# A change to a kernel

A Trainium2 kernel in raw Bass. Each change is traced through the code before it is run; then its result is given, and at the end why.

## The inputs

From the reference program:

~~~python
D_MODEL = 1024
BATCH = 1
SEQ = 512
DEPTH = 2
CHUNK = 64
N_META = 16
SSM_GROUP = 16
SSM_GROUPS = D_MODEL // SSM_GROUP
SSM_STATE = 64
SSM_DT_MIN = 1e-3
SSM_DT_MAX = 1e-1
N_HEADS = 16
N_KV_HEADS = 4
HEAD_DIM = 64
Q_PER_KV = N_HEADS // N_KV_HEADS
WINDOW = 128
WINDOW_CHUNKS = WINDOW // CHUNK
QKV_DIM = (N_HEADS + 2 * N_KV_HEADS) * HEAD_DIM
D_FF = -(-8 * D_MODEL // (3 * 256)) * 256
RMS_EPS = 1e-5
NEG_INF = -1e30
kernel_name = "interleaved_s5_swa_sink_hybrid"
_drawn_inputs = setup_inputs
def setup_inputs(seed: int = 0) -> dict:
    key = jax.random.key(seed)
    ks = jax.random.split(key, 24)
    n_ssm = (DEPTH + 1) // 2
    n_att = DEPTH // 2
    f32 = jnp.float32
    nrm = lambda k, shape, s: jax.random.normal(k, shape, f32) * s
    n_idx = jnp.arange(SSM_STATE, dtype=f32)
    return {
        "x": nrm(ks[0], (BATCH, SEQ, D_MODEL), 1.0),
        "meta_tokens": nrm(ks[1], (N_META, D_MODEL), 1.0),
        "ln_mix": 1.0 + nrm(ks[2], (DEPTH, D_MODEL), 0.02),
        "ln_ffn": 1.0 + nrm(ks[3], (DEPTH, D_MODEL), 0.02),
        "ssm_lam_re": -0.5 + nrm(ks[4], (n_ssm, SSM_GROUPS, SSM_STATE), 0.01),
        "ssm_lam_im": math.pi * n_idx[None, None, :] + nrm(ks[5], (n_ssm, SSM_GROUPS, SSM_STATE), 0.01),
        "ssm_log_dt": jax.random.uniform(ks[6], (n_ssm, SSM_GROUPS), f32,
                                         minval=math.log(SSM_DT_MIN), maxval=math.log(SSM_DT_MAX)),
        "ssm_b_re": nrm(ks[7], (n_ssm, SSM_GROUPS, SSM_STATE, SSM_GROUP), (2 * SSM_GROUP) ** -0.5),
        "ssm_b_im": nrm(ks[8], (n_ssm, SSM_GROUPS, SSM_STATE, SSM_GROUP), (2 * SSM_GROUP) ** -0.5),
        "ssm_c_re": nrm(ks[9], (n_ssm, SSM_GROUPS, SSM_GROUP, SSM_STATE), SSM_STATE ** -0.5),
        "ssm_c_im": nrm(ks[10], (n_ssm, SSM_GROUPS, SSM_GROUP, SSM_STATE), SSM_STATE ** -0.5),
        "ssm_d": nrm(ks[11], (n_ssm, D_MODEL), 1.0),
        "ssm_w_glu_a": nrm(ks[12], (n_ssm, D_MODEL, D_MODEL), D_MODEL ** -0.5),
        "ssm_w_glu_b": nrm(ks[13], (n_ssm, D_MODEL, D_MODEL), D_MODEL ** -0.5),
        "attn_w_qkv": nrm(ks[14], (n_att, D_MODEL, QKV_DIM), D_MODEL ** -0.5),
        "attn_b_qkv": nrm(ks[15], (n_att, QKV_DIM), 0.02),
        "attn_sinks": nrm(ks[16], (n_att, N_HEADS), 0.5),
        "attn_w_o": nrm(ks[17], (n_att, N_HEADS * HEAD_DIM, D_MODEL), (N_HEADS * HEAD_DIM) ** -0.5),
        "attn_b_o": nrm(ks[18], (n_att, D_MODEL), 0.02),
        "ffn_w_gate": nrm(ks[19], (DEPTH, D_MODEL, D_FF), D_MODEL ** -0.5),
        "ffn_w_up": nrm(ks[20], (DEPTH, D_MODEL, D_FF), D_MODEL ** -0.5),
        "ffn_w_down": nrm(ks[21], (DEPTH, D_FF, D_MODEL), D_FF ** -0.5),
        "ln_f": 1.0 + nrm(ks[22], (D_MODEL,), 0.02),
    }
def setup_inputs(seed=0):
    import zlib
    import numpy as np
    out = dict(_drawn_inputs(seed))
    spreads = {}
    factors = {'ln_mix': 5.061,
     'ln_ffn': 2.93,
     'ssm_lam_re': 64.0,
     'attn_b_qkv': 2.863,
     'attn_sinks': 64.0,
     'attn_b_o': 19.821,
     'ln_f': 7.964}
    for name, (base, spread) in spreads.items():
        noise = np.random.default_rng([zlib.crc32(name.encode()), seed]).standard_normal(out[name].shape)
        drawn = base * np.exp(spread * noise) if base else spread * noise
        out[name] = __import__('jax').numpy.asarray(drawn.astype(out[name].dtype))
    for name, factor in factors.items():
        out[name] = (out[name] * factor).astype(out[name].dtype)
    return out
~~~

## The kernel

This version passes the check below. Parts that the changes do not touch are left out, as marked.

~~~python
import math
from contextlib import ExitStack
import concourse.bass as bass
from concourse import mybir
F32 = mybir.dt.float32
F32R = mybir.dt.float32r
ALU = mybir.AluOpType
ACT = mybir.ActivationFunctionType
AX_X = mybir.AxisListType.X
P = 128
D = 1024
KB = D // P
SEQ, META = 512, 16
L = SEQ + META
HALF = L // 2
EPS = 1e-5
# ... lines 17 to 21 left out
BATCHES = 8
TA = 8
PB = PAIRS // BATCHES
# ... lines 25 to 34 left out
BLOCKS = SEQ // QB
BAND = 2 * CHUNK
WIN = META + BAND
WINDOWS = SEQ // CHUNK - 1
HALVES = ((0, 0), (0, 1), (1, 0), (1, 1))
ROWS = 32
STEPS = KV_HEADS * BLOCKS
GLU_EARLY = 6
# ... lines 43 to 50 stand in the diff
FF = -(-8 * D // (3 * 256)) * 256
FB = FF // P
DOWN_TILES = ((0, 6), (6, 6), (12, 5), (17, 5))
QUAD_GLU, N_GLU = 0, 4
QUAD_UP = (4, 28)
N_UP = FB // 2
QUAD_DOWN = (QUAD_UP[0] + N_UP, QUAD_UP[1] + N_UP)
N_DOWN = 4
QUAD_KV = QUAD_DOWN[0] + 2 * N_DOWN
# ... lines 60 to 66 left out
def trunk(nc, x, meta_tokens, ln_mix, ln_ffn, lam_re, lam_im, log_dt, b_re, b_im, c_re, c_im,
          ssm_d, w_glu_a, w_glu_b, w_qkv, b_qkv, sinks, w_o, b_o, w_gate, w_up, w_down, ln_f, out):
    ctx = ExitStack()
    with ctx:
# ... lines 71 to 77 left out
        residual = sb("residual", [P, KB, L])
# ... lines 79 to 95 left out
        ones = sb("ones", [P, P])
# ... lines 97 to 101 left out
        mean_sq = sb("mean_sq", [P, 8])
        rstd = sb("rstd", [P, 8])
        banks = ctx.enter_context(nc.psum_tensor("banks", [P, 8, 512], F32))
        y_dram = nc.dram_tensor("y_dram", (BATCHES, T, GROUP, GB, C), F32, kind="Internal").ap()
        k_dram = nc.dram_tensor("k_dram", (BATCHES, PB, 2, GROUP, 2 * T - 1, GROUP), F32, kind="Internal").ap()
# ... lines 107 to 121 left out
        gate = sb("gate", [P, 2, L])
        prod = sb("prod", [P, 2, L])
        square = sb("square", [P, L])
        sq_sum = sb("sq_sum", [P, L])
        rstd_row = sb("rstd_row", [P, L])
        diag = sb("diag", [P, L])
        tokens = ExitStack()
        xt = sb("xt", [C, T, D], scope=tokens)
        tokens.close()
# ... lines 131 to 196 left out
        scaled = sb("scaled", [P, KB, L], scope=last_input)
# ... lines 198 to 209 left out
        w_rounded, w_split, w_used = sem("w_rounded"), sem("w_split"), sem("w_used")
        gate_ready, gate_scaled, pre_ready = sem("gate_ready"), sem("gate_scaled"), sem("pre_ready")
        up_taken, added, a_rounded, a_split = sem("up_taken"), sem("added"), sem("a_rounded"), sem("a_split")
        squared, sq_added = sem("squared"), sem("sq_added")
        mean_summed, mean_taken, rstd_ready = sem("mean_summed"), sem("mean_taken"), sem("rstd_ready")
# ... lines 215 to 235 left out
        scaled_ready, out_tr, out_left, out_right = sem("scaled_ready"), sem("out_tr"), sem("out_left"), sem("out_right")
        half_summed, part_added = sem("half_summed"), sem("part_added")
# ... lines 238 to 240 left out
        def half_tokens(h):
            return slice(META + h * SEQ // 2, META + (h + 1) * SEQ // 2)
# ... lines 243 to 246 left out
        def parts_of(n):
            return [(0, FIRST, 512 - FIRST), (FIRST, L - FIRST, 0)] if n == L else [(META, SEQ, 0)]
        def bank_view(first, n):
            if n != L:
                return banks[:, first, 0:SEQ]
            return banks[:, first:first + 2, :].rearrange("p b c -> p (b c)")[:, 512 - FIRST:512 - FIRST + L]
        def tokens_of(ap, n):
            return ap if n == L else ap[:, META:L]
        def layer_rows(full, short, m, n):
            return rows(full, m, 0, L) if n == L else rows(short, m, 0, SEQ)
        def cols(ap, n):
            return ap.rearrange("p (h c) -> p h c", h=2) if n == L else ap[:, META:L]
        def norm_tiles(n):
            return (88, 6, 0) if n == L else (128, 4, META)
        def rows(ap, m, a=0, e=L):
            return ap[:, m, a:e] if isinstance(m, int) else ap[:, bass.ds(m, 1), a:e].rearrange("p o c -> p (o c)")
        def gain_of(name, m):
            return vecs[:, VEC[name] + m:VEC[name] + m + 1] if isinstance(m, int) else vecs[:, bass.ds(m + VEC[name], 1)]
# ... lines 265 to 276 left out
        def _(sp):
            def load_tile(quad, tile, src, rows=KB, wait=True):
                if wait:
                    sp.wait_ge(w_split, 4 * quad + 2 * tile - 2)
                sp.dma_start(raw[:, tile, 0:rows, :], src).then_inc(raw_loaded[tile], 16)
            def by_rows(w):
                return w.rearrange("(k p) n -> p k n", p=P)
            def place_lags(b):
                sp.wait_ge(k_copied, b + 1)
                sp.dma_start(k_dram[b, :, :, :, T - 1:, :].rearrange("r j q t c -> (r j q) (t c)"),
                             k_lag[:, b % 2].rearrange("p t c -> p (t c)")).then_inc(k_stored, 16)
                if b == 0:
                    sp.wait_ge(zeros_stored, 16)
                if b >= 2:
                    sp.wait_ge(y_ready, b - 1)
                sp.wait_ge(k_stored, 16 * (b + 1))
                for s in range(T):
                    sp.dma_start(
                        k_toep[(T - 1 - s) * GROUP:(T - s) * GROUP, b % 2],
                        k_dram[b, :, :, :, T - 1 - s:2 * T - 1 - s, :].rearrange("r j q t c -> q (r j) (t c)"),
                    ).then_inc(toep_placed, 16)
# ... lines 298 to 302 left out
            for i, (k, w) in enumerate((("b_re", b_re), ("b_im", b_im))):
                sp.dma_start(braw[k][:], w.rearrange("o (r j) n q -> (o r) (j n q)", j=2)).then_inc(bc_loaded[i], 16)
            for i in range(4):
                if i == 2:
                    for n, (k, w) in enumerate((("c_re", c_re), ("c_im", c_im))):
# ... lines 308 to 310 left out
                sp.dma_start(xt[META // T:C, 2 * i:2 * i + 2, :], xv[:, 2 * i:2 * i + 2, :]).then_inc(x_loaded[i], 16)
                sp.dma_start(xt[0:META // T, 2 * i:2 * i + 2, :], mv[:, 2 * i:2 * i + 2, :]).then_inc(x_loaded[i], 16)
# ... lines 313 to 317 left out
                sp.dma_start(d_diag[j * GROUP:(j + 1) * GROUP],
                             ssm_d.rearrange("o (r j q) -> o j r q", j=2, q=GROUP)[:, j].to_broadcast([GROUP, PAIRS, GROUP])).then_inc(consts_loaded, 16)
            sp.dma_start(sink_row[:], sinks[0:1, :].to_broadcast([P, HEADS])).then_inc(consts_loaded, 16)
            for name, v, n in (("ln_ffn0", ln_ffn[0], KB), ("ln_mix1", ln_mix[1], KB), ("ln_ffn1", ln_ffn[1], KB),
                               ("ln_f", ln_f, KB), ("b_o", b_o[0], KB), ("b_qkv", b_qkv[0], 12)):
                sp.dma_start(vecs_row[VEC[name]:VEC[name] + n, :], v.rearrange("(k p) -> k p", p=P)).then_inc(consts_loaded, 16)
# ... lines 324 to 334 stand in the diff
                        sp.wait_ge(gt_split, b - 1)
                        for g in range(GB // 2, GB):
                            sp.dma_start(y_feat[g * GROUP:(g + 1) * GROUP, b % 2],
                                         y_dram[b, :, :, g, :].rearrange("s q c -> q s c")).then_inc(y_placed[b % 2], 16)
                load_tile(i, 0, by_rows(w_glu_b[0])[:, :, 2 * P * i:2 * P * (i + 1)], wait=i > 0)
                load_tile(i, 1, by_rows(w_glu_a[0])[:, :, 2 * P * i:2 * P * (i + 1)], wait=i > 0)
            def load_ffn(layer):
                with sp.Fori(0, N_UP, 1) as i:
                    load_tile(QUAD_UP[layer] + i, 0, by_rows(w_gate[layer])[:, :, bass.ds(i * (2 * P), 2 * P)])
                    load_tile(QUAD_UP[layer] + i, 1, by_rows(w_up[layer])[:, :, bass.ds(i * (2 * P), 2 * P)])
                with sp.Fori(0, N_DOWN, 1) as i:
                    for t, (k0, nk) in enumerate(DOWN_TILES):
                        load_tile(QUAD_DOWN[layer] + 2 * i + t // 2, t % 2,
                                  by_rows(w_down[layer])[:, k0:k0 + nk, bass.ds(i * (2 * P), 2 * P)], rows=nk)
# ... lines 349 to 368 left out
        def _(pool):
# ... lines 370 to 374 left out
            nc.gpsimd.memset(ones[:], 1.0)
# ... lines 376 to 388 left out
            nc.gpsimd.tensor_tensor(rstd[0:C, 0:T], mean_sq[0:C, 0:T], neg_half[0:C, 0:T], ALU.pow).then_inc(rstd0, 1)
            def turns(b):
# ... lines 391 to 402 left out
                nc.gpsimd.tensor_tensor(grid, grid, cross.rearrange("p n a f -> p n (a f)"), ALU.add).then_inc(turn_ready, 1)
            def reads(b):
# ... lines 405 to 415 left out
                nc.gpsimd.tensor_tensor(flat_table, flat_table, cross.rearrange("p n t q -> p n (t q)"), ALU.add).then_inc(read_ready, 1)
# ... lines 417 to 428 left out
            def norm(index, n):
                tt, nt, _ = norm_tiles(n)
                pool.wait_ge(mean_taken, index + 1)
                nc.gpsimd.tensor_tensor(rstd[0:tt, 0:nt], mean_sq[0:tt, 0:nt], neg_half[0:tt, 0:nt],
                                        ALU.pow).then_inc(rstd_ready, 1)
            def feed_forward(layer, n, it0):
                a, e = (0, L) if n == L else (META, L)
                with pool.Fori(0, N_UP, 1) as i:
                    for j in range(2):
                        pool.wait_ge(gate_ready, 2 * i + (2 * it0 + j + 1))
                        nc.gpsimd.tensor_tensor(gate[:, j, a:e], gate[:, j, a:e], rstd_row[:, a:e], ALU.mult).then_inc(gate_scaled, 1)
# ... lines 440 to 442 left out
            pool.wait_ge(w_used, 4 * QUAD_KV)
# ... lines 444 to 446 left out
            for h in range(2):
                pool.wait_ge(mean_taken, 3 + h + 1)
# ... lines 449 to 451 left out
        def _(act):
            def round_weights(quad, off, wait=2, high=w_high):
                quad, off = quad + off // 4, off % 4
                slot, j = off // 2, off % 2
                act.wait_ge(raw_loaded[slot], 16 * (quad + 1))
                if wait:
                    act.wait_ge(w_used, 4 * quad + off + 1 - wait)
# ... lines 459 to 462 left out
            def squares(s):
# ... lines 464 to 466 left out
                nc.scalar.activation(banks[0:C, 6:8, :], xt[:, s, :].rearrange("c (h n) -> c h n", h=2), ACT.Square, accum_out=mean_sq[0:C, s:s + 1]).then_inc(x_squared, 1)
# ... lines 468 to 585 left out
            for b in range(BATCHES - 1):
# ... lines 587 to 591 left out
                if 1 <= b < BATCHES - 2:
                    read_starts(b + 2)
                    lags(b + 1)
                elif b == BATCHES - 2:
# ... lines 596 to 598 left out
                if b + 2 < BATCHES:
                    side(b + 2)
                    front(b + 2)
                if b == BATCHES - 4:
                    round_weights(QUAD_GLU, 0, wait=0)
                if b + 2 == BATCHES - 1:
                    lags(BATCHES - 1)
            for b in range(BATCHES - 2, BATCHES):
                gelu(b)
                store_outputs(b)
                if b == BATCHES - 1:
# ... lines 610 to 612 left out
                if b == BATCHES - 2:
                    round_input(b - 1)
            round_weights(QUAD_GLU, 3, wait=0, high=g_high)
            round_input(BATCHES - 1)
            def updated(k, m, n, gain):
                act.wait_ge(added, k + 1)
                act.wait_ge(sq_added, k)
                a, e = (0, L) if n == L else (META, L)
                if gain != "ln_f":
                    x_m = rows(x1_high, m, 0, SEQ) if gain == "ln_ffn1" else rows(x_high, m, a, e)
                    nc.scalar.mul(x_m, rows(residual, m, a, e), gain_of(gain, m)).then_inc(x_rounded, 1)
                nc.scalar.activation(square[:, a:e], rows(residual, m, a, e), ACT.Square).then_inc(squared, 1)
            def gated(quad, it, func, n):
                for j in range(2):
                    act.wait_ge(w_used, 4 * quad + j + 1)
                    if it > 0:
                        act.wait_ge(up_taken, 2 * it - 1 + j)
                    nc.scalar.activation(tokens_of(gate[:, j], n), bank_view(2 * j, n), func).then_inc(gate_ready, 1)
                    if it > 0:
                        round_weights(quad, 2 + j)
                for j in range(2):
                    round_weights(quad, 4 + j, wait=2 if it > 0 else 4)
            for i in range(N_GLU):
                gated(QUAD_GLU + i, i, ACT.Sigmoid, L)
                for j in range(2):
                    updated(2 * i + j, 2 * i + j, L, "ln_ffn0")
# ... lines 639 to 641 left out
            def feed_forward(layer, n, it0, adds0, index, gain):
                a, e = (0, L) if n == L else (META, L)
                def up(i, first=False):
                    quad = QUAD_UP[layer] + i
                    for j in range(2):
                        round_weights(quad, 2 + j)
                        if first and j == 0:
                            spread_norm(index, n)
                        act.wait_ge(pre_ready, 2 * i + (2 * N_UP * layer + j + 1))
                        nc.scalar.activation(gate[:, j, a:e], gate[:, j, a:e], ACT.Silu).then_inc(gate_ready, 1)
                    for j in range(2):
                        round_weights(quad, 4 + j)
                        act.wait_ge(up_taken, 2 * i + (2 * it0 + j + 1))
                        nc.scalar.copy(layer_rows(a_high, a1_high, 2 * i + j, n), prod[:, j, a:e]).then_inc(a_rounded, 1)
                def down(i, last):
                    quad = QUAD_DOWN[layer] + 2 * i
                    for off in range(6):
                        round_weights(quad, 2 + off)
                    for j in range(2):
                        if not last:
                            round_weights(quad, 8 + j)
                        updated(2 * i + (adds0 + j), 2 * i + j, n, gain)
                up(0, first=True)
                with act.Fori(1, N_UP, 1) as i:
                    up(i)
                if layer == 0:
                    with act.Fori(0, N_DOWN, 1) as i:
                        down(i, False)
                else:
                    with act.Fori(0, N_DOWN - 1, 1) as i:
# ... lines 672 to 684 stand in the diff
                if off == 0:
                    spread_norm(1, L)
                act.wait_ge(kv_scaled, off + 1)
                dst = k_t[:, off, 0, :] if off < 2 else v_t[:, off - 2, :]
                first = VEC["b_qkv"] + HEADS * HD // P + off
                nc.scalar.activation(dst, (gate if off < 2 else prod)[:, off % 2, :], ACT.Identity,
                                     bias=vecs[:, first:first + 1]).then_inc(kv_ready, 1)
            def query_block(i):
# ... lines 693 to 696 left out
                nc.scalar.activation(q_t[:, kv % 2, j, :], gate[:, j, 0:SEQ], ACT.Identity, scale=SCALE,
                                     bias=q_bias[:, i:i + 1]).then_inc(q_ready, 1)
            def exponentials(s):
                b = s % BLOCKS
                act.wait_ge(shifted, s + 1)
                for h, c in HALVES:
                    w = META + CHUNK if b == 0 and c == 0 else WIN
# ... lines 704 to 722 left out
            for h in range(2):
                ins = nc.scalar.copy(v_meta[h * ROWS:h * ROWS + META, :], banks[h * ROWS:h * ROWS + META, 2, 0:KV_HEADS * HD])
# ... lines 725 to 738 left out
            for m in range(KB):
                round_weights(QUAD_WO, 2 + m)
                updated(2 * KB + m, m, SEQ, "ln_ffn1")
            feed_forward(1, SEQ, N_GLU + N_UP, 3 * KB, 2, "ln_f")
            for j in range(4):
                act.wait_ge(rstd_ready, 4 + j // 2)
                act.wait_ge(out_tr, 2 * j + 1)
                nc.scalar.mul(out_row[:, j, 0:D // 2], banks[:, OUT_BANKS[j][0], :], rstd[:, j:j + 1]).then_inc(out_left, 1)
        @block.vector
        def _(dve):
# ... lines 749 to 755 left out
            def split_weights(quad, off, high=w_high, low=w_low):
                quad, off = quad + off // 4, off % 4
                slot, j = off // 2, off % 2
                dve.wait_ge(w_rounded, 4 * quad + (off + 1))
                nc.vector.tensor_tensor(low[:, j], raw[:, slot, :, j * P:(j + 1) * P], high[:, j],
                                        ALU.subtract).then_inc(w_split, 1)
            TT, TS, STT = nc.vector.tensor_tensor, nc.vector.tensor_scalar, nc.vector.scalar_tensor_tensor
            r = {k: v[:] for k, v in row.items()}
            dve.wait_ge(rows_loaded, 48)
            TS(dt_log2[:], dt_log[:], LOG2E, None, ALU.mult).then_inc(dt_arg, 1)
            step(TS(r["lam_re"], r["lam_re"], -1e-4, None, ALU.min))
# ... lines 767 to 779 left out
            TS(r["turns"], r["angle"], 1.0 / (2 * math.pi), ROUND, ALU.mult, ALU.add).then_inc(mag_arg, 1)
# ... lines 781 to 787 left out
            TS(r["abs_angle"], r["abs_angle"], -1.0, math.pi / 2, ALU.mult, ALU.add).then_inc(angle_ready, 1)
# ... lines 789 to 857 left out
            TS(mean_sq[0:C, 0:T], mean_sq[0:C, 0:T], 1.0 / D, EPS, ALU.mult, ALU.add).then_inc(mean_ready0, 1)
# ... lines 859 to 871 left out
            TS(power_im[:, :, 1], by_pair[:, 1], -1.0, None, ALU.mult).then_inc(powers_ready, 1)
# ... lines 873 to 887 left out
            TT(nat["b_im"][:], nat["b_im"][:], nat_t, ALU.add).then_inc(nat_ready, 1)
# ... lines 889 to 911 left out
            step(TT(diag_mask[:], ident[0:2 * GROUP, 0:GROUP], ident[0:2 * GROUP, GROUP:2 * GROUP], ALU.add))
# ... lines 913 to 919 left out
            for b in range(BATCHES):
# ... lines 921 to 929 left out
                TT(v[:, 0], v[:, 0], cross[:, 1], ALU.add)
                step(TT(v[:, 1], v[:, 1], cross[:, 0], ALU.subtract))
                for i in range(2):
                    ins = nc.vector.tensor_tensor_scan(v[:, i], flat(decay_row[:, b % 2]), v[:, i], 0.0, ALU.mult, ALU.add)
# ... lines 934 to 939 left out
                TT(out[:, 1], v[:, 1], cross[:, 0], ALU.add).then_inc(state_ready, 1)
                if b + 2 < BATCHES:
                    make_injection(b + 2)
                if 2 <= b < BATCHES - 2:
                    split_input(b - 2)
                if b == BATCHES - 2:
                    split_weights(QUAD_GLU, 0)
            split_input(BATCHES - 4)
            dve.wait_ge(k_ready, BATCHES)
            split_weights(QUAD_GLU, 1)
            split_input(BATCHES - 3)
            split_input(BATCHES - 2)
            for j in range(2):
                split_weights(QUAD_GLU, 2 + j, g_high, g_low)
            split_input(BATCHES - 1)
            dve.wait_ge(read_ready, BATCHES)
            step(nc.vector.memset(sq_sum[:], 0.0))
            def updated(k, m, n, gain):
                a, e = (0, L) if n == L else (META, L)
                if gain != "ln_f":
                    dve.wait_ge(x_rounded, k + 1)
                    high, low = (x1_high, x1_low) if gain == "ln_ffn1" else (x_high, x_low)
                    x0, x1 = (0, SEQ) if gain == "ln_ffn1" else (a, e)
                    STT(rows(low, m, x0, x1), rows(residual, m, a, e), gain_of(gain, m), rows(high, m, x0, x1),
                        ALU.mult, ALU.subtract).then_inc(x_split, 1)
                else:
                    dve.wait_ge(added, k + 1)
                    TS(rows(scaled, m, a, e), rows(residual, m, a, e), gain_of(gain, m), None, ALU.mult).then_inc(scaled_ready, 1)
                dve.wait_ge(squared, k + 1)
                TT(sq_sum[:, a:e], sq_sum[:, a:e], square[:, a:e], ALU.add).then_inc(sq_added, 1)
            for i in range(N_GLU):
                quad = QUAD_GLU + i
                for j in range(2):
                    split_weights(quad, (2 if i > 0 else 4) + j)
                for j in range(2):
                    dve.wait_ge(w_used, 4 * quad + 2 + j + 1)
                    dve.wait_ge(gate_ready, 2 * i + j + 1)
                    TT(prod[:, j], bank_view(4 + 2 * j, L), gate[:, j], ALU.mult).then_inc(up_taken, 1)
                    dve.wait_ge(up_taken, 2 * i + j + 1)
                    res = residual[:, 2 * i + j].rearrange("p (c s) -> p s c", s=T)
                    TT(res, res, prod[:, j].rearrange("p (s c) -> p s c", s=T), ALU.add).then_inc(added, 1)
                    if i > 0:
                        split_weights(quad, 4 + j)
                for j in range(2):
                    updated(2 * i + j, 2 * i + j, L, "ln_ffn0")
            def norm(index, n):
                tt, nt, _ = norm_tiles(n)
                dve.wait_ge(mean_summed, index + 1)
                TS(mean_sq[0:tt, 0:nt], banks[0:tt, 7, 0:nt], 1.0 / D, EPS, ALU.mult, ALU.add).then_inc(mean_taken, 1)
                nc.vector.memset(sq_sum[:], 0.0)
                dve.wait_ge(rstd_ready, index + 1)
                for t in range(nt):
                    ins = TS(diag[0:tt, t * tt:(t + 1) * tt], ident[0:tt, 0:tt], rstd[0:tt, t:t + 1], None, ALU.mult)
# ... lines 993 to 999 stand in the diff
                    quad = QUAD_UP[layer] + i
                    for j in range(2):
                        if first and j == 0:
                            split_weights(quad, 2)
                            dve.wait_ge(rstd_copied, index + 1)
                        dve.wait_ge(w_used, 4 * quad + (j + 1))
                        TT(tokens_of(gate[:, j], n), bank_view(2 * j, n), tokens_of(rstd_row[:], n), ALU.mult).then_inc(pre_ready, 1)
                        if not (first and j == 0):
                            split_weights(quad, 2 + j)
                    for j in range(2):
                        dve.wait_ge(w_used, 4 * quad + (2 + j + 1))
                        dve.wait_ge(gate_scaled, 2 * i + (2 * N_UP * layer + j + 1))
                        TT(tokens_of(prod[:, j], n), bank_view(4 + 2 * j, n), tokens_of(gate[:, j], n), ALU.mult).then_inc(up_taken, 1)
                        split_weights(quad, 4 + j)
                        dve.wait_ge(a_rounded, 2 * i + (2 * N_UP * layer + j + 1))
                        TT(layer_rows(a_low, a1_low, 2 * i + j, n), prod[:, j, a:e], layer_rows(a_high, a1_high, 2 * i + j, n),
                           ALU.subtract).then_inc(a_split, 1)
                def down(i, last):
                    quad = QUAD_DOWN[layer] + 2 * i
                    for off in range(6):
                        split_weights(quad, 2 + off)
                    for j in range(2):
                        dve.wait_ge(w_used, 4 * quad + (6 + j + 1))
                        r_m = rows(residual, 2 * i + j)
                        TT(tokens_of(r_m, n), tokens_of(r_m, n), bank_view(2 * j, n), ALU.add).then_inc(added, 1)
                        if not last:
                            split_weights(quad, 8 + j)
                        updated(2 * i + (adds0 + j), 2 * i + j, n, gain)
                up(0, first=True)
                with dve.Fori(1, N_UP, 1) as i:
                    up(i)
                if layer == 0:
                    with dve.Fori(0, N_DOWN, 1) as i:
                        down(i, False)
# ... lines 1034 to 1059 stand in the diff
            for j in range(2):
                TS(neg_sink[j * HD:(j + 1) * HD], sink_row[j * HD:(j + 1) * HD].rearrange("p (k j h) -> p k j h", k=KV_HEADS, j=2)[:, :, j, :],
                   -1.0, None, ALU.mult)
            for off in range(4):
                split_weights(QUAD_KV, 2 + off)
                if off == 0:
                    dve.wait_ge(rstd_copied, 2)
                dve.wait_ge(w_used, 4 * QUAD_KV + off + 1)
                TT((gate if off < 2 else prod)[:, off % 2], bank_view(2 * off, L), rstd_row[:], ALU.mult).then_inc(kv_scaled, 1)
            def query_block(i):
                dve.wait_ge(w_used, 4 * QUAD_Q + i + 1)
# ... lines 1071 to 1074 left out
                TT(gate[:, i % 2, 0:SEQ], banks[:, i % 2, :], rstd_row[:, META:], ALU.mult).then_inc(q_scaled, 1)
            def softmax_shift(s):
# ... lines 1077 to 1079 left out
                if b == 0:
                    nc.vector.reduce_max(row_max[:, :, 0], sc[:, :, 0, 0:META + CHUNK], AX_X)
# ... lines 1082 to 1087 left out
            def normalize(s):
                b, i = s % BLOCKS, s % 2
                dve.wait_ge(prob_ready, s + 1)
                step(TT(denom[:, i], denom[:, i], sink_exp[:, i], ALU.add))
# ... lines 1092 to 1095 left out
                if b == 0:
                    for c, w in ((0, CHUNK), (1, BAND)):
                        TT(pb[:, :, c, 0:w], prob_e[:, :, c, META:META + w], denom[:, i, :, c:c + 1].to_broadcast([P, 2, w]), ALU.mult)
                else:
                    TT(pb, prob_e[:, :, :, META:], denom[:, i].unsqueeze(3).to_broadcast([P, 2, 2, BAND]), ALU.mult)
                TT(prob_m[:, i, :, 0:META].rearrange("p (h c) k -> p h c k", h=2), prob_e[:, :, :, 0:META],
                   denom[:, i].unsqueeze(3).to_broadcast([P, 2, 2, META]), ALU.mult).then_inc(prob_scaled, 1)
# ... lines 1103 to 1106 left out
            for i in range(FIRST_QUERIES):
                split_weights(QUAD_Q, 2 + i)
                query_block(i)
            dve.wait_ge(pads_cleared, 1)
            for s in range(STEPS + 2):
# ... lines 1112 to 1116 left out
                if s % 2 and s < QUERY_STEPS:
                    i = FIRST_QUERIES + s // 2
                    query_block(i)
                    split_weights(QUAD_Q, 2 + i)
            for m in range(KB):
                dve.wait_ge(w_used, 4 * QUAD_WO + m + 1)
                STT(residual[:, m, META:], banks[:, m % 4, 0:SEQ], vecs[:, VEC["b_o"] + m:VEC["b_o"] + m + 1],
                    residual[:, m, META:], ALU.add, ALU.add).then_inc(added, 1)
                split_weights(QUAD_WO, 2 + m)
                updated(2 * KB + m, m, SEQ, "ln_ffn1")
            norm(2, SEQ)
            feed_forward(1, SEQ, N_GLU + N_UP, 3 * KB, 2, "ln_f")
            for j in range(4):
                if j == 1:
                    last_mean(1)
                dve.wait_ge(rstd_ready, 4 + j // 2)
                dve.wait_ge(out_tr, 2 * j + 2)
                TS(out_row[:, j, D // 2:], banks[:, OUT_BANKS[j][1], :], rstd[:, j:j + 1], None, ALU.mult).then_inc(out_right, 1)
        @block.tensor
        def _(pe):
            def product(quad, off, first_k, nk, xh, xl, bank, n, start=True, stop=True, each=None, w_k=0, used=True, high=w_high, low=w_low, parts=None):
                quad, off = quad + off // 4, off % 4
                j = off % 2
                pe.wait_ge(w_split, 4 * quad + (off + 1))
                parts = parts or parts_of(n)
                for k in range(w_k, w_k + nk):
                    if each:
                        each(k)
                    for w, xx in ((high, xh), (high, xl), (low, xh)):
                        for h, (c0, cn, b0) in enumerate(parts):
                            last_one = k == w_k + nk - 1 and w is low
                            base = -META if xx.shape[2] == SEQ else 0
                            ins = nc.tensor.matmul(banks[:, bank + h, b0:b0 + cn], w[:, j, k, :],
                                                   xx[:, first_k + k, c0 + base:c0 + base + cn],
                                                   start=start and k == 0 and w is high and xx is xh,
                                                   stop=stop and last_one)
                if used:
                    ins.then_inc(w_used, 1)
                return ins
# ... lines 1156 to 1277 left out
            def early_glu(off, k0, k1):
                product(QUAD_GLU, off, 0, k1 - k0, glu_high, glu_low, 2 * off, L, start=k0 == 0, stop=False, used=False,
                        w_k=k0, each=lambda k: pe.wait_ge(gt_split, k + 1))
# ... lines 1281 to 1288 left out
            for b in range(BATCHES - 2):
# ... lines 1290 to 1308 left out
            lags(BATCHES - 1)
            additions(BATCHES - 1)
            for r_ in range(PB):
                outputs(BATCHES - 2, r_)
                early_glu(0, r_, r_ + 1)
            outputs(BATCHES - 1, 0, 1)
            early_glu(0, 4, 5)
            outputs(BATCHES - 1, 2, 3)
            early_glu(0, 5, GLU_EARLY)
            early_glu(1, 0, GLU_EARLY)
            def last_features(k):
                pe.wait_ge(gt_split, k + 1)
                for off in range(2):
                    product(QUAD_GLU, off, 0, 1, glu_high, glu_low, 2 * off, L, start=False, stop=k == KB - 1,
                            w_k=k, used=k == KB - 1)
            last_features(KB - 2)
            pe.wait_ge(k_copied, BATCHES)
            product(QUAD_GLU, 2, 0, GLU_AHEAD, glu_high, glu_low, 4, L, stop=False, used=False, high=g_high, low=g_low)
            last_features(KB - 1)
            product(QUAD_GLU, 2, 0, KB - GLU_AHEAD, glu_high, glu_low, 4, L, start=False, w_k=GLU_AHEAD, high=g_high, low=g_low)
            pe.wait_ge(gelu_ready, BATCHES)
            product(QUAD_GLU, 3, 0, KB, glu_high, glu_low, 6, L, high=g_high, low=g_low)
            for i in range(1, N_GLU):
                for off in range(4):
                    pe.wait_ge(gate_ready if off < 2 else up_taken, 2 * i + (off % 2 - 1))
                    product(QUAD_GLU + i, off, 0, KB, glu_high, glu_low, 2 * off, L)
            def mean(index, n):
                tt, nt, c0 = norm_tiles(n)
                pe.wait_ge(sq_added, KB * (index + 1))
                for t in range(nt):
                    ins = nc.tensor.matmul(banks[0:tt, 7, t:t + 1], sq_sum[:, c0 + t * tt:c0 + (t + 1) * tt], ones[:, 0:1],
                                           start=True, stop=True)
                ins.then_inc(mean_summed, 1)
            def spread(index, n):
                tt, nt, _ = norm_tiles(n)
                pe.wait_ge(diag_ready, index + 1)
                for t in range(nt):
                    o = rstd_banks(n)[:, t // 3, (t % 3) * tt:(t % 3 + 1) * tt] if n == L else rstd_banks(n)[:, t * tt:(t + 1) * tt]
# ... lines 1347 to 1363 stand in the diff
                                                  scaled[:, 4 * side + k, META + j * P:META + (j + 1) * P], ident[:])
                    ins.then_inc(out_tr, 1)
            def first_quad(quad, index, n, bank_free, up_free, x=(x_high, x_low)):
                for off in range(4):
                    if off < 2:
                        pe.wait_ge(*bank_free[off])
# ... lines 1370 to 1373 left out
                    product(quad, off, 0, KB, *x, 2 * off, n,
# ... lines 1375 to 1379 left out
            def feed_forward(layer, n, it0, adds0, index, bank_free):
                x = (x_high, x_low) if n == L else (x1_high, x1_low)
                acts = (a_high, a_low) if n == L else (a1_high, a1_low)
                first_quad(QUAD_UP[layer], index, n, bank_free, 2 * it0 - 1 if layer == 0 else None, x)
                with pe.Fori(1, N_UP, 1) as i:
                    for off in range(4):
                        if off < 2:
                            pe.wait_ge(pre_ready, 2 * i + (2 * N_UP * layer + off - 1))
                        else:
                            pe.wait_ge(up_taken, 2 * i + (2 * it0 + off % 2 - 1))
                        product(QUAD_UP[layer] + i, off, 0, KB, *x, 2 * off, n)
                def down(i, offs=8):
                    q = QUAD_DOWN[layer] + 2 * i
                    for off in range(offs):
                        k0, nk = DOWN_TILES[off // 2]
                        if off < 2:
# ... lines 1396 to 1402 stand in the diff
                    with pe.Fori(0, N_DOWN, 1) as i:
                        down(i)
                else:
# ... lines 1406 to 1422 stand in the diff
                if half != 1:
                    if i < 2:
                        pe.wait_ge(kv_scaled, 1)
                    else:
                        pe.wait_ge(q_scaled, i - 1)
                n = KB if half is None else KB // 2
                product(QUAD_Q, i, 0, n, x_high, x_low, i % 2, SEQ, start=half != 1, stop=half != 0,
                        w_k=KB // 2 if half == 1 else 0, used=half != 0)
            def scores(s):
# ... lines 1432 to 1436 left out
                for h, c in HALVES:
# ... lines 1438 to 1440 left out
                    for j in range(2):
                        q = q_t[hs, kv % 2, j, chunk * CHUNK:(chunk + 1) * CHUNK]
                        o = scores_of(s)[j * CHUNK:(j + 1) * CHUNK, h, c]
                        if chunk < 2:
                            ins = nc.tensor.matmul(o[:, 0:META + (chunk + 1) * CHUNK], q, keys[:, 0:META + (chunk + 1) * CHUNK], start=True, stop=True)
                        else:
                            first = META + (chunk - 1) * CHUNK
                            nc.tensor.matmul(o[:, 0:META], q, keys[:, 0:META], start=True, stop=True)
                            ins = nc.tensor.matmul(o[:, META:], q, keys[:, first:first + BAND], start=True, stop=True)
                ins.then_inc(scores_ready, 1)
            def transpose_probs(s):
# ... lines 1452 to 1454 left out
                for i, (h, c) in enumerate(HALVES):
# ... lines 1456 to 1462 left out
            def values(s):
# ... lines 1464 to 1468 left out
                for h in range(2):
                    nc.tensor.matmul(banks[h * HD:(h + 1) * HD, 7, 0:2 * P], v_meta[h * ROWS:h * ROWS + META, vs],
                                     prob_tm[h * ROWS:h * ROWS + META, s % 2].rearrange("k c q -> k (c q)"), start=True, stop=False)
# ... lines 1472 to 1481 left out
            for w in range(WINDOWS):
                for t in range(2):
                    nc.tensor.transpose(banks[:, 4 + w // 2, (w % 2) * 2 * P + t * P:(w % 2) * 2 * P + (t + 1) * P],
                                        v_t[:, t, META + w * CHUNK:META + w * CHUNK + BAND], ident[:])
            for t in range(2):
                for h in range(2):
                    ins = nc.tensor.matmul(banks[h * ROWS:h * ROWS + META, 2, t * P:(t + 1) * P], v_t[:, t, 0:META], ident[:],
# ... lines 1489 to 1493 left out
            for s in range(STEPS + 2):
# ... lines 1495 to 1502 left out
                if s in WO_STEPS:
                    m, k0 = WO_STEPS[s]
                    if k0 == 0:
                        pe.wait_ge(q_scaled, KB - 1 + m)
                    pe.wait_ge(o_split, (k0 // 2 + 1) * BLOCKS)
                    product(QUAD_WO, m, 0, 2, o_high, o_low, m, SEQ, start=k0 == 0, stop=False, w_k=k0, used=False)
            pe.wait_ge(o_split, STEPS)
            for m in range(KB):
                if m >= 4:
                    pe.wait_ge(added, 2 * KB + m - 3)
                if m < 2:
                    product(QUAD_WO, m, 0, KB - WO_EARLY, o_high, o_low, m, SEQ, start=False, w_k=WO_EARLY)
# ... lines 1515 to 1522 stand in the diff
        "ssm_c_re", "ssm_c_im", "ssm_d", "ssm_w_glu_a", "ssm_w_glu_b", "attn_w_qkv", "attn_b_qkv", "attn_sinks",
        "attn_w_o", "attn_b_o", "ffn_w_gate", "ffn_w_up", "ffn_w_down", "ln_f"]
def kernel(**inputs):
    import numpy as _np
    import concourse.bacc as _bacc
    from concourse import mybir as _mybir
# ... lines 1529 to 1535 left out
    args.append(nc.dram_tensor("out", (1, SEQ, D), F32, kind="ExternalOutput").ap())
# ... lines 1537 to 1539 left out
~~~

## The check

Each version is built for the chip and then run in the instruction-level simulator with its race detector on. The run must end, and the outputs must be finite and agree with the reference within bounds. A version can fail by a data race, a semaphore race, a deadlock, NaN or inf, wrong values, a read of memory that it has not written, or a refusal by the build. The simulator fills memory that was never written with NaN and refuses most reads of bytes that still belong to an earlier tile.

## Change 1, to the kernel above

~~~diff
--- before.py
+++ after.py
@@ -43,8 +43,9 @@
 GLU_AHEAD = 3
 FIRST_QUERIES = 3
 QUERY_STEPS = 2 * (KB - FIRST_QUERIES)
-HALF_BANKS = ((1, 3), (0, 2))
-OUT_BANKS = ((4, 6), (7, 1), (3, 2), (0, 5))
+HALF_BANKS = (1, 3)
+MEAN_BANKS = (5, 2)
+OUT_BANKS = ((4, 6), (7, 1), (0, 2), (3, 5))
 WO_STEPS = {QUERY_STEPS + i: (i % 2, 2 * (i // 2)) for i in range(STEPS - QUERY_STEPS)}
 WO_EARLY = 2 * (len(WO_STEPS) // 2)
 SCALE = 1.0 / math.sqrt(HD)
@@ -324,11 +325,12 @@
             sp.wait_ge(zeros_made, 1)
             sp.dma_start(k_dram.rearrange("b r j q t c -> (b r j q) (t c)")[:, 0:(T - 1) * GROUP].rearrange("(p m) n -> p m n", p=P),
                          k_toep[:, 0, 0:BATCHES, 0:(T - 1) * GROUP]).then_inc(zeros_stored, 16)
-            place_lags(0)
+            for b in range(2):
+                place_lags(b)
             sp.wait_ge(u_tr, 8)
             for i in range(N_GLU):
                 if i == 1:
-                    for b in range(1, BATCHES):
+                    for b in range(2, BATCHES):
                         place_lags(b)
                     for b in range(BATCHES - 2, BATCHES):
                         sp.wait_ge(y_stored, 16 * (b + 1))
@@ -672,13 +674,11 @@
                         down(i, False)
                     for off in range(6):
                         round_weights(QUAD_DOWN[layer] + 2 * (N_DOWN - 1), 2 + off)
+                    updated(adds0 + KB - 2, KB - 2, n, gain)
                     for h in range(2):
                         r_h = half_tokens(h)
-                        for j, dst in enumerate((square, gate[:, 0])):
-                            act.wait_ge(added, adds0 + KB - 2 + 2 * h + j + 1)
-                            if j == 0:
-                                act.wait_ge(sq_added, adds0 + KB - 2 + h)
-                            nc.scalar.activation(dst[:, r_h], residual[:, KB - 2 + j, r_h], ACT.Square).then_inc(squared, 1)
+                        act.wait_ge(added, adds0 + KB - 1 + h + 1)
+                        nc.scalar.activation(gate[:, 0, r_h], residual[:, KB - 1, r_h], ACT.Square).then_inc(squared, 1)
             feed_forward(0, L, N_GLU, KB, 0, "ln_mix1")
             for off in range(4):
                 round_weights(QUAD_KV, 2 + off)
@@ -993,7 +993,7 @@
                 ins.then_inc(diag_ready, 1)
             def last_mean(h):
                 dve.wait_ge(mean_summed, 3 + h + 1)
-                TS(mean_sq[:, 2 * h:2 * h + 2], banks[:, 5, 2 * h:2 * h + 2], 1.0 / D, EPS, ALU.mult, ALU.add).then_inc(mean_taken, 1)
+                TS(mean_sq[:, 2 * h:2 * h + 2], banks[:, MEAN_BANKS[h], 2 * h:2 * h + 2], 1.0 / D, EPS, ALU.mult, ALU.add).then_inc(mean_taken, 1)
             def feed_forward(layer, n, it0, adds0, index, gain):
                 a, e = (0, L) if n == L else (META, L)
                 def up(i, first=False):
@@ -1034,26 +1034,24 @@
                 else:
                     with dve.Fori(0, N_DOWN - 1, 1) as i:
                         down(i, False)
+                    quad = QUAD_DOWN[layer] + 2 * (N_DOWN - 1)
                     for off in range(6):
-                        split_weights(QUAD_DOWN[layer] + 2 * (N_DOWN - 1), 2 + off)
-                    for j in range(2):
-                        dve.wait_ge(w_used, 4 * (QUAD_DOWN[layer] + 2 * (N_DOWN - 1)) + (4 + j + 1))
-                        r_m = rows(residual, KB - 2 + j, META, L)
-                        TT(r_m, r_m, banks[:, 2 * j, 0:SEQ], ALU.add).then_inc(part_added, 1)
+                        split_weights(quad, 2 + off)
+                    dve.wait_ge(w_used, 4 * quad + 6)
+                    r_m = rows(residual, KB - 1, META, L)
+                    TT(r_m, r_m, banks[:, 2, 0:SEQ], ALU.add).then_inc(part_added, 1)
+                    dve.wait_ge(w_used, 4 * quad + 7)
+                    r_m = rows(residual, KB - 2, META, L)
+                    TT(r_m, r_m, banks[:, 0, 0:SEQ], ALU.add).then_inc(added, 1)
+                    dve.wait_ge(part_added, 1)
+                    updated(adds0 + KB - 2, KB - 2, n, gain)
                     for h in range(2):
                         r_h = half_tokens(h)
-                        for j in range(2):
-                            m = KB - 2 + j
-                            dve.wait_ge(part_added, j + 1)
-                            dve.wait_ge(half_summed, 2 * h + j + 1)
-                            TT(residual[:, m, r_h], residual[:, m, r_h], banks[:, HALF_BANKS[h][j], 0:SEQ // 2], ALU.add).then_inc(added, 1)
-                            dve.wait_ge(added, adds0 + KB - 2 + 2 * h + j + 1)
-                            TS(scaled[:, m, r_h], residual[:, m, r_h], gain_of(gain, m), None, ALU.mult).then_inc(scaled_ready, 1)
-                            if j == 0:
-                                dve.wait_ge(squared, adds0 + KB - 2 + 2 * h + 1)
-                                TT(sq_sum[:, r_h], sq_sum[:, r_h], square[:, r_h], ALU.add).then_inc(sq_added, 1)
-                                if h == 1:
-                                    last_mean(0)
+                        dve.wait_ge(half_summed, h + 1)
+                        TT(residual[:, KB - 1, r_h], residual[:, KB - 1, r_h], banks[:, HALF_BANKS[h], 0:SEQ // 2], ALU.add).then_inc(added, 1)
+                        dve.wait_ge(added, adds0 + KB - 1 + h + 1)
+                        TS(scaled[:, KB - 1, r_h], residual[:, KB - 1, r_h], gain_of(gain, KB - 1), None, ALU.mult).then_inc(scaled_ready, 1)
+                    last_mean(0)
             norm(0, L)
             feed_forward(0, L, N_GLU, KB, 0, "ln_mix1")
             norm(1, L)
@@ -1347,17 +1345,17 @@
                     ins = nc.tensor.matmul(o, ones[0:tt, :], diag[0:tt, t * tt:(t + 1) * tt], start=True, stop=True)
                 ins.then_inc(rstd_spread, 1)
             def last_mean(h):
-                pe.wait_ge(sq_added, 4 * KB - 2 + h + 1)
-                pe.wait_ge(squared, 4 * KB - 2 + 2 * h + 2)
+                pe.wait_ge(sq_added, 4 * KB - 1)
+                pe.wait_ge(squared, 4 * KB - 1 + h + 1)
                 for t in range(2 * h, 2 * h + 2):
                     tokens = slice(META + t * P, META + (t + 1) * P)
-                    nc.tensor.matmul(banks[:, 5, t:t + 1], sq_sum[:, tokens], ones[:, 0:1], start=True, stop=False)
-                    ins = nc.tensor.matmul(banks[:, 5, t:t + 1], gate[:, 0, tokens], ones[:, 0:1], start=False, stop=True)
+                    nc.tensor.matmul(banks[:, MEAN_BANKS[h], t:t + 1], sq_sum[:, tokens], ones[:, 0:1], start=True, stop=False)
+                    ins = nc.tensor.matmul(banks[:, MEAN_BANKS[h], t:t + 1], gate[:, 0, tokens], ones[:, 0:1], start=False, stop=True)
                 ins.then_inc(mean_summed, 1)
             def out_block(j):
                 for side, bank in enumerate(OUT_BANKS[j]):
-                    pe.wait_ge(scaled_ready, KB - 2 + 2 * (j // 2) + 2)
-                    if bank == 5:
+                    pe.wait_ge(scaled_ready, KB - 1 + j // 2 + 1)
+                    if bank in MEAN_BANKS:
                         pe.wait_ge(mean_taken, 5)
                     for k in range(4):
                         ins = nc.tensor.transpose(banks[:, bank, k * P:(k + 1) * P],
@@ -1396,7 +1394,7 @@
                             pe.wait_ge(added, 2 * i + (adds0 - 1 + off))
                         if off == 2:
                             pe.wait_ge(a_split, 2 * N_UP * (layer + 1))
-                        product(q, off, k0, nk, *acts, 2 * (off % 2), n, start=off < 2, stop=off >= offs - 2)
+                        product(q, off, k0, nk, *acts, 2 * (off % 2), n, start=off < 2, stop=off >= 6 or off == offs - 1)
                 pe.wait_ge(pre_ready, 2 * N_UP * (layer + 1))
                 pe.wait_ge(a_split, 2 * N_UP * (layer + 1) - 2)
                 if layer == 0:
@@ -1406,17 +1404,13 @@
                     with pe.Fori(0, N_DOWN - 1, 1) as i:
                         down(i)
                     down(N_DOWN - 1, 6)
+                    q = QUAD_DOWN[layer] + 2 * (N_DOWN - 1)
                     k0, nk = DOWN_TILES[3]
+                    product(q, 6, k0, nk, *acts, 0, n, start=False)
                     for h in range(2):
                         r_h = half_tokens(h)
-                        for j in range(2):
-                            if h == 1 and j == 1:
-                                last_mean(0)
-                                out_block(0)
-                            if h == 1:
-                                pe.wait_ge(part_added, j + 1)
-                            product(QUAD_DOWN[layer] + 2 * (N_DOWN - 1), 6 + j, k0, nk, *acts, HALF_BANKS[h][j], n,
-                                    used=False, parts=[(r_h.start, SEQ // 2, 0)]).then_inc(half_summed, 1)
+                        product(q, 7, k0, nk, *acts, HALF_BANKS[h], n, used=False,
+                                parts=[(r_h.start, SEQ // 2, 0)]).then_inc(half_summed, 1)
             feed_forward(0, L, N_GLU, KB, 0, [(gate_ready, 2 * N_GLU - 1), (gate_ready, 2 * N_GLU)])
             first_quad(QUAD_KV, 1, L, [(added, 2 * KB - 1), (added, 2 * KB)], None)
             def query_block(i, half=None):
@@ -1515,8 +1509,10 @@
                 else:
                     product(QUAD_WO, m, 0, KB, o_high, o_low, m % 4, SEQ)
             feed_forward(1, SEQ, N_GLU + N_UP, 3 * KB, 2, [(added, 2 * KB + 5), (added, 2 * KB + 7)])
+            last_mean(0)
+            out_block(0)
+            last_mean(1)
             out_block(1)
-            last_mean(1)
             out_block(2)
             out_block(3)
 _INS = ["x", "meta_tokens", "ln_mix", "ln_ffn", "ssm_lam_re", "ssm_lam_im", "ssm_log_dt", "ssm_b_re", "ssm_b_im",
~~~

### Trace

**Step 1. The hunks, in order.**
1. Constants: `HALF_BANKS = (1, 3)`, new `MEAN_BANKS = (5, 2)`, and `OUT_BANKS` blocks 2 and 3 become (0, 2) and (3, 5).
2. SP: `place_lags(1)` moves ahead of `sp.wait_ge(u_tr, 8)` and the first GLU loads. It touches `k_dram`, `k_toep[:, 1]`, `k_copied`, `k_stored`, `toep_placed`.
3. ACT tail: one full `updated` for row 6, then two half squares of row 7 into `gate[:, 0]`. It touches `squared`.
4. DVE `last_mean`: bank by `MEAN_BANKS[h]`.
5. DVE tail: row 7 partial from bank 2, row 6 whole from bank 0, then two halves of row 7. It touches `part_added`, `added`, `scaled_ready`, `sq_added`.
6. PE `last_mean` and `out_block`: banks and thresholds.
7. PE `down`: the `stop` rule.
8. PE tail: product 6 whole into bank 0, product 7 in halves into banks 1 and 3.
9. PE end: the order of means and output blocks.

**Step 2. The moved lag placement.** Can SP now block for ever? `place_lags(1)` waits `k_copied >= 2` before the GLU raw loads are issued. The printed ACT code first uses those loads in `round_weights(QUAD_GLU, 0, wait=0)` at b = 4, while `lags(b + 1)` in the loop starts with lags(2), so lags(1) comes earlier. The x, constant and vector loads are already issued. No printed producer of the second `k_copied` needs a later SP transfer; its exact lines are left out.

**Step 3. Memory and counts of that move.** The zeros DMA reads `k_toep[:, 0, ...]`, and batch 1 writes `k_toep[:, 1]`. It reads `k_dram[1]` after `k_stored >= 32`, and the zeros were awaited at b = 0. Could batch 1's increments of `toep_placed` now meet batch 0's wait? The Trainium skill warns about DMAs in flight sharing one semaphore. Previously only a `u_tr` wait and two load issues stood between the two batches, neither awaiting batch 0's placements, so this overlap is not created by the move unless `u_tr` reaching 8 implied it. PE's waits on `toep_placed` are left out. Whether slot 1 overlays memory that `u_tr` released is also not printed; slot 0 of the same tensor was already written before that wait. A small residue remains here.

**Step 4. Accumulation flags.** `down(i)` with offs = 8: offs 6 and 7 stop, as before. With offs = 6: off 4 (bank 0) has stop False, off 5 (bank 2) stop True. `product(q, 6, ..., 0, n, start=False)` then continues bank 0 and stops. Starts in banks 1 and 3 clear only those banks' bits. Bank 0 holds tiles 0, 2, 4, 6 for row 6; bank 2 holds 1, 3, 5 and the halves supply tile 7. The sums are complete.

**Step 5. Weight semaphores in the last two quads.** Let q be `QUAD_DOWN[1] + 2 * (N_DOWN - 1)`, the first of the last two quads. DVE splits offs 2 to 7, so `w_split` reaches 4q + 8, which product 7 waits for. ACT's rounding of off 7 waits `w_used >= 4q + 6`, given by off 5; off 6 waits 4q + 5. Product 6 raises `w_used` to 4q + 7, which the new DVE wait needs. Product 7 uses `used=False`; no printed wait asks for 4q + 8. DVE does all splits before its waits, so no cycle forms.

**Step 6. DVE adds.** `added` is 30 after i = 0..2 (24 + 6). PE's off 0 at i = 3 waits 29, the read of bank 0 at i = 2; off 1 waits 30, the read of bank 2. DVE reads bank 2 after 4q + 6, while PE writes only bank 0, then 1 and 3. DVE reads bank 0 after 4q + 7, so after product 6. `added` becomes 31. `updated(30, 6, ...)` waits `added >= 31`, so the read of `residual[:, 6]` follows its write. Does the half add of row 7 see the partial result? `dve.wait_ge(part_added, 1)` comes before it. The Trainium skill says the DVE's DRAIN does not secure such a read, and here a semaphore does.

**Step 7. Halves.** Product parts are (16, 256, 0) and (272, 256, 0). `a1_high` has width SEQ, so base is -16 and the columns are 0..255 and 256..511. Output is columns 0..255 of banks 1 and 3, which is what DVE reads after `half_summed` 1 and 2. The adds raise `added` to 32 and 33, and the waits are 24 + 7 + h + 1 = 32, 33. Each `scaled` write follows that wait. Banks 1 and 3 were last printed as output-projection banks, drained by adds up to 24, and PE has since waited 30.

**Step 8. Squares.** ACT's `updated(30, ...)` waits `added >= 31`, `sq_added >= 30`, and gives `squared` 31. DVE adds it and gives `sq_added` 31. ACT then waits 32 and 33 and squares each half into `gate[:, 0]`, giving `squared` 32 and 33. PE's `last_mean` waits `sq_added >= 31` and `squared >= 32 + h`: exact in both cases. `sq_sum` holds rows 0 to 6, `gate` row 7, so all eight rows are counted once. The overwritten gate's readers finished in the up loop, before PE's wait for `a_split` 44.

**Step 9. Mean banks.** `last_mean(1)` writes bank 2 columns 2 and 3. Is DVE's partial read of bank 2 finished? `sq_added` 31 comes from an instruction issued after DVE's `part_added` wait, so PE is ordered behind that read. The DVE read uses `banks[:, MEAN_BANKS[h], 2h:2h+2]`, the same columns. Each column's two-matmul group closes before the next opens. Bank 5 serves only mean 0 in the tail.

**Step 10. Output blocks.** `scaled_ready` is 7 after rows 0 to 6, then 8 and 9. Blocks 0 and 1 wait 8 and read tokens of half 0; blocks 2 and 3 wait 9. Banks 4 and 6 were read under `up_taken`. Bank 7 was read by `norm(2)` and last by ACT's `spread_norm`. Bank 1 was read by the half 0 add before `scaled_ready` 8; bank 3 likewise before 9. Bank 0 was read before `added` 31, which DVE waited on. Banks 2 and 5 wait `mean_taken >= 5`, three norms plus both means, so their reads are done. DVE's concurrent h = 1 writes of `scaled[:, 7]` touch other tokens than blocks 0 and 1 read.

**Step 11. Deadlock at the end.** PE order: mean 0, block 0, mean 1, block 1, block 2. DVE: both halves, mean 0 (`mean_summed` 4), output 0, then mean 1 (`mean_summed` 5) before output 1. Mean 1 on PE needs ACT's `squared` 33, which follows `added` 33, issued before any DVE wait on means. Pool needs `mean_taken` 4 and 5. Output 0 waits `out_tr` 2 from block 0, which stands before mean 1 on PE. Everything advances; block 2's wait for 5 is met without block 2.

**Step 12. Weighing.** The tail's counts, banks and orders agree. The riskiest new access is `last_mean(1)` writing bank 2, closed by `dve.wait_ge(part_added, 1)` ahead of the `sq_added` that PE waits for. The remaining doubt is the earlier `place_lags(1)`, whose `k_toep` neighbours and `toep_placed` waits are not printed. The forecast is a pass.

Verdict before the run: it passes the check (chance of passing: 86 in 100).

### Result

The version passed the check. It also gave the right result on a Trainium2 chip.

## Why change 1 passed

A near version failed with a data race:

~~~text
PsumBankConflict: PSUM bank conflict (core 0): PE WRITE(banks) and the earlier DVE READ(banks) both use PSUM bank 5, partitions 0-31, and nothing orders them: the earlier instruction is DVE instruction #840 and engine PE is only synchronized with DVE instructions through #838.
Prior Instruction I-3053 : DVE TensorScalarPtr wait:S[mean_summed]>=4 out=[dt.float32@mean_sq_set:[[8, 128], [1, 2]]] in=[dt.float32@banks_set+2560:[[4096, 128], [1, 2]], 0.0009765625, 0.00001] op0=AluOpType.mult reverse0=False op1=AluOpType.add reverse1=False apply_transpose=False is_tensor_scalar_addr=False is_scalar_tensor_tensor=False is_tensor_tensor_scan=False negate_second_output=False  update:S[mean_taken]++1
[cut]
~~~

From that version to this one:

~~~diff
--- before.py
+++ after.py
@@ -45,4 +45,5 @@
 QUERY_STEPS = 2 * (KB - FIRST_QUERIES)
 HALF_BANKS = (1, 3)
+MEAN_BANKS = (5, 2)
 OUT_BANKS = ((4, 6), (7, 1), (0, 2), (3, 5))
 WO_STEPS = {QUERY_STEPS + i: (i % 2, 2 * (i // 2)) for i in range(STEPS - QUERY_STEPS)}
@@ -993,5 +994,5 @@
             def last_mean(h):
                 dve.wait_ge(mean_summed, 3 + h + 1)
-                TS(mean_sq[:, 2 * h:2 * h + 2], banks[:, 5, 2 * h:2 * h + 2], 1.0 / D, EPS, ALU.mult, ALU.add).then_inc(mean_taken, 1)
+                TS(mean_sq[:, 2 * h:2 * h + 2], banks[:, MEAN_BANKS[h], 2 * h:2 * h + 2], 1.0 / D, EPS, ALU.mult, ALU.add).then_inc(mean_taken, 1)
             def feed_forward(layer, n, it0, adds0, index, gain):
                 a, e = (0, L) if n == L else (META, L)
@@ -1349,11 +1350,11 @@
                 for t in range(2 * h, 2 * h + 2):
                     tokens = slice(META + t * P, META + (t + 1) * P)
-                    nc.tensor.matmul(banks[:, 5, t:t + 1], sq_sum[:, tokens], ones[:, 0:1], start=True, stop=False)
-                    ins = nc.tensor.matmul(banks[:, 5, t:t + 1], gate[:, 0, tokens], ones[:, 0:1], start=False, stop=True)
+                    nc.tensor.matmul(banks[:, MEAN_BANKS[h], t:t + 1], sq_sum[:, tokens], ones[:, 0:1], start=True, stop=False)
+                    ins = nc.tensor.matmul(banks[:, MEAN_BANKS[h], t:t + 1], gate[:, 0, tokens], ones[:, 0:1], start=False, stop=True)
                 ins.then_inc(mean_summed, 1)
             def out_block(j):
                 for side, bank in enumerate(OUT_BANKS[j]):
                     pe.wait_ge(scaled_ready, KB - 1 + j // 2 + 1)
-                    if bank == 5:
+                    if bank in MEAN_BANKS:
                         pe.wait_ge(mean_taken, 5)
                     for k in range(4):
~~~

The easiest place to break was PE's second mean. PE issues `last_mean(0)`, `out_block(0)`, `last_mean(1)`. Before the second mean it waits only for `sq_added` 31, `squared` 33 and, in `out_block(0)`, `scaled_ready` 8, which an earlier DVE multiply gives. `squared` 33 follows the DVE add that brings `added` to 33, but not DVE's own `last_mean(0)`, which stands two DVE instructions later, after the `scaled` multiply. So nothing orders DVE's read of mean 0 before PE's write of mean 1.

`MEAN_BANKS = (5, 2)` makes that harmless: mean 0 is read from bank 5 and mean 1 is written to bank 2. The near version kept both in bank 5. Its message names DVE #840, which waits `mean_summed` 4 and reads `banks`, while PE is synchronized only through #838. The PE write is likely the first matmul of `last_mean(1)`, and #838 likely the h = 1 add. Columns 0:2 and 2:4 differ, but the PSUM page says two engines collide by bank and quadrant, not by address.

Bank 2's earlier reads, ending with the row 7 partial add, precede `sq_added` 31. Later reuse of banks 2 and 5 by `out_block(2)` and `out_block(3)` waits `mean_taken` 5 through `if bank in MEAN_BANKS:`.

The trace in hindsight. The forecast was right. Step 9 came nearest to deciding it: it placed the second mean in bank 2 and closed DVE's earlier read of that bank by `part_added` and `sq_added` 31. It never asked whether DVE's read of mean 0 is finished when PE writes mean 1, which is the pair the near version failed on.

Step 9 is false in "Bank 5 serves only mean 0 in the tail": `OUT_BANKS` block 3 is (3, 5), so `out_block(3)` also writes bank 5. Step 10 covers that write with the wait for 5.

Steps 2 and 3 rested on left-out lines: who raises `k_copied`, PE's waits on `toep_placed`, and the neighbours of `k_toep`. The simulator pass settles these for its race check; the right result on the chip is separate evidence.

To carry over. When two small results are produced by PE and read by DVE in turn, check that the second write is ordered behind the first read or lies in another PSUM bank or quadrant; separate columns of one bank and quadrant do not suffice.
